# A change to a kernel

A Trainium2 kernel in raw Bass. Each change is traced through the code before it is run; then its result is given, and at the end why.

## The inputs

From the reference program:

~~~python
D_MODEL = 1024
BATCH = 1
SEQ = 256
DEPTH = 2
N_MIXERS = 2
Q_BLOCK = 128
ROPE_THETA = 10000.0
NORM_EPS = 1e-6
DIFF_HEAD_DIM = 64
DIFF_HEADS = D_MODEL // (2 * DIFF_HEAD_DIM)
DIFF_QK_WIDTH = DIFF_HEADS * 2 * DIFF_HEAD_DIM
DIFF_V_DIM = 2 * DIFF_HEAD_DIM
DIFF_V_WIDTH = DIFF_HEADS * DIFF_V_DIM
MLA_NOPE = 128
MLA_ROPE = 64
MLA_QK_DIM = MLA_NOPE + MLA_ROPE
MLA_V = 128
MLA_HEADS = D_MODEL // MLA_V
MLA_Q_LORA = 3 * D_MODEL // 8
MLA_KV_LORA = D_MODEL // 4
MLA_A_WIDTH = MLA_Q_LORA + MLA_KV_LORA + MLA_ROPE
N_GROUPS = 8
EXPERTS_PER_GROUP = 8
N_EXPERTS = N_GROUPS * EXPERTS_PER_GROUP
TOP_K = 2
EXPERT_FF = D_MODEL // 4
DEPTH_2 = 1
HEAD_DIM = 64
N_HEADS_SWA = D_MODEL // (2 * HEAD_DIM)
N_KV_SWA = max(1, N_HEADS_SWA // 4)
N_HEADS_FOX = D_MODEL // (2 * HEAD_DIM)
WINDOW = 128
BLOCK = 128
D_FF = ((8 * D_MODEL // 3 + 127) // 128) * 128
CONV_WIDTH = 3
EPS = 1e-6
NEG = -1e30
Q_A = N_HEADS_SWA * HEAD_DIM
KV_A = N_KV_SWA * HEAD_DIM
F_B = N_HEADS_FOX
def setup_inputs(seed=0):
    out = dict(first_inputs(seed))
    for name, value in second_inputs(seed + 1).items():
        if name != "x":
            out[name + "_2"] = value
    return out
def setup_inputs(seed=0):
    import zlib
    import numpy as np
    out = dict(_drawn_inputs(seed))
    spreads = {}
    factors = {'diff_lambda_k2': 4.106,
     'mla_q_a_norm': 5.603,
     'mla_kv_a_norm': 2.992,
     'mla_q_norm': 7.694,
     'mla_k_norm': 5.313,
     'moe_b_group': 3.882,
     'moe_b_expert': 3.93,
     'b_ada_2': 3.371,
     'g_attn_2': 7.717,
     'b_f_2': 3.42,
     'sinks_2': 170.309,
     'g_mlp_2': 4.803,
     'conv_b_2': 8.0}
    for name, (base, spread) in spreads.items():
        noise = np.random.default_rng([zlib.crc32(name.encode()), seed]).standard_normal(out[name].shape)
        drawn = base * np.exp(spread * noise) if base else spread * noise
        out[name] = __import__('jax').numpy.asarray(drawn.astype(out[name].dtype))
    for name, factor in factors.items():
        out[name] = (out[name] * factor).astype(out[name].dtype)
    return out
~~~

## The kernel

This version passes the check below. Parts that the changes do not touch are left out, as marked.

~~~python
import math
from contextlib import ExitStack
import numpy as np
import concourse.bass as bass
from concourse import mybir
ALU = mybir.AluOpType
ACT = mybir.ActivationFunctionType
F32 = mybir.dt.float32
I32 = mybir.dt.int32
AX = mybir.AxisListType.X
P = 128
S = 256
# ... lines 13 to 37 left out
HEADS = 8
# ... lines 39 to 74 left out
    diagonal, earlier = np.where(k <= q, q - k, FAR), np.where(q + P - k < WINDOW, q + P - k, FAR)
    dist = np.concatenate([diagonal, earlier, diagonal], 1)
    before = (np.arange(P)[:, None] < np.arange(P)[None, :]).astype(np.float32)
# ... lines 78 to 82 left out
def build(nc, t, out):
    with ExitStack() as ctx:
# ... lines 85 to 105 left out
        BC = sb("BC", [P, 10240])
# ... lines 107 to 112 left out
        for name, width in KEPT.items():
            at[name] = konst[:, offset:offset + width]
            offset += width
        ident, ones, before = at["ident"], at["ones"], at["before"]
        later = {}
        for name, width in LATER.items():
# ... lines 119 to 145 left out
        bank = [ctx.enter_context(nc.psum_tensor(f"bank{i}", [P, NB], F32)) for i in range(8)]
# ... lines 147 to 202 left out
        def norm_stage(tile_ready, gain, shift=None, extra=(), late_root=False, half_rows=None):
# ... lines 204 to 235 left out
            def turn(pe, tt):
                if late_root:
                    tile_ready(pe, tt)
                else:
                    pe.wait_ge(*scaled(tt + 1))
                rows = X if late_root else hn
                for c in range(DC):
                    i = nc.tensor.transpose(bank[4 + 2 * tt + c // 4][:, (c % 4) * P:(c % 4 + 1) * P],
                                            rows[:, tt, c:D:DC], ident)
                    if c % 4 == 3:
                        i.then_inc(turned.sem, 1)
# ... lines 247 to 268 left out
            st.square, st.root, st.scale, st.turn, st.evac, st.tile = square, root, scale, turn, evac, tile
# ... lines 270 to 272 left out
        def close_tensor(pe, products, norm):
            products.product(pe, 0)
            norm.turn(pe, 0)
# ... lines 276 to 316 left out
        def close_tensor_short(pe, products, norm, warm=0):
# ... lines 318 to 321 left out
            norm.turn(pe, 0)
# ... lines 323 to 327 left out
        class OutStage:
# ... lines 329 to 336 left out
            def turn_bank(self, tt, g):
                return bank[((2, 3), (5, 7))[tt][g]]
            def turn_heads(self, pe, tt, g, heads_ready):
                heads_ready(pe, tt, g)
                for k in range(4):
                    c = 4 * g + k
                    i = nc.tensor.transpose(self.turn_bank(tt, g)[:, k * P:(k + 1) * P], hn[:, tt, c * P:(c + 1) * P], ident)
                i.then_inc(self.turned.sem, 1)
            def evac_heads(self, eng, tt, g):
                eng.wait_ge(*self.turned(2 * tt + g + 1))
                dst = hT[:, 4 * g:4 * g + 4, tt * P:(tt + 1) * P]
                ps = self.turn_bank(tt, g)[:, :].rearrange("p (c s) -> p c s", c=4)
# ... lines 349 to 440 left out
        def project_stage(name, ready, lhs, blocks, evac, fold=None, sbanks=(0, 1, 2, 3), turn_next=None, parted=None,
                          column=None, second=None, amid=None):
            st = Stage()
            copied = shared("product_copied", TT * len(blocks))
# ... lines 445 to 448 left out
            def tensor(pe):
                for n, (w, parts) in enumerate(blocks):
                    if n >= 2:
                        pe.wait_ge(*copied(2 * (n - 1)))
# ... lines 453 to 492 left out
            def drain(eng):
                for n, (w, parts) in enumerate(blocks):
                    block_ready(eng, n)
                    for tt in range(TT):
                        evac(eng, n, tt, ps(n, tt)[:, 0:w]).then_inc(copied.sem, 1)
                    if fold:
                        fold(eng, n)
            st.tensor, st.drain, st.copied = tensor, drain, copied
# ... lines 501 to 510 left out
                        return a[:, 0:cn * wd].rearrange("p (c n) -> p c n", c=cn)
                    u = plan(view, src[:, c0:c0 + cn, col0 + n0:col0 + n0 + wd])
                    parts.append((u, view, cn, False))
                blocks.append((wd, parts))
            return blocks
        def turn_stage(name, ready, jobs, by=None, fill_ready=None, banks=(4, 5), signal="turn_done"):
            st = Stage()
            fills = jobs if isinstance(jobs[0], list) else [jobs[i:i + 2] for i in range(0, len(jobs), 2)]
            by_scalar = [f % 2 == 1 if by is None else f in by for f in range(len(fills))]
            turned, out_v, out_a = (shared(signal, len(fills)), shared("turn_out_v", by_scalar.count(False)),
                                    shared("turn_out_a", by_scalar.count(True)))
            def left(eng, f):
                (eng.wait_ge(*(out_a if by_scalar[f] else out_v)(by_scalar[0:f + 1].count(by_scalar[f]))))
            def tensor(pe, first=0, last=len(fills)):
                if first == 0:
                    ready(pe)
                for f in range(first, last):
                    if f >= len(banks):
                        left(pe, f - len(banks))
                    if fill_ready:
                        fill_ready(pe, f)
                    for k, (src, w, dst, scale) in enumerate(fills[f]):
                        for tt in range(TT):
                            i = nc.tensor.transpose(bank[banks[f % len(banks)]][0:w, k * S + tt * P:k * S + (tt + 1) * P],
                                                    src(tt), ident)
                    i.then_inc(turned.sem, 1)
            def evac(eng, scalar, first, last):
                for f, fill in enumerate(fills):
                    if by_scalar[f] != scalar or not first <= f < last:
                        continue
                    eng.wait_ge(*turned(f + 1))
                    for k, (src, w, dst, scale) in enumerate(fill):
                        ps = bank[banks[f % len(banks)]][0:w, k * S:(k + 1) * S]
                        if scalar and scale is not None:
                            i = nc.scalar.activation(dst, ps, ACT.Identity, scale=scale)
                        elif scalar:
                            i = nc.scalar.activation(dst, ps, ACT.Copy)
                        elif scale is not None:
                            i = nc.vector.tensor_scalar(dst, ps, scale, None, ALU.mult)
                        else:
                            i = nc.vector.tensor_copy(dst, ps)
                    i.then_inc((out_a if scalar else out_v).sem, 1)
            def vector(dve, first=0, last=len(fills)):
                evac(dve, False, first, last)
            def scalar(act, first=0, last=len(fills)):
                evac(act, True, first, last)
            def done(eng):
                eng.wait_ge(*out_v(by_scalar.count(False)))
                eng.wait_ge(*out_a(by_scalar.count(True)))
            st.tensor, st.vector, st.scalar, st.ready, st.left = tensor, vector, scalar, done, left
            return st
# ... lines 562 to 568 stand in the diff
            outs = 1 if mix else maps
            by_channel = out.by_channel
            scored, masked, maxed = (shared("head_scored", maps * items), shared("head_masked", maps * items),
                                     shared("head_maxed", TT * sink))
            exped, mixed, turned = (shared("head_exped", items), shared("head_mixed", items if mix or by_channel else 0),
                                    shared("head_turned", items))
            copied, summed, stored = (shared("head_copied", items), shared("head_summed", items),
                                      shared("head_stored", items))
            nmax, den, rden, dsink = (stat[:, a:a + 6].rearrange("p (b m) -> p b m", b=3) for a in (16, 24, 32, 40))
            turned_p = turned_in.rearrange("p (b s) -> p b s", b=3)
# ... lines 579 to 585 stand in the diff
                ready(pe)
                def score(i):
                    tt, h, w = place(i)
                    if i >= ahead:
                        pe.wait_ge(*masked(maps * (i - ahead + 1)))
                    if beside:
                        beside.keys_ready(pe, i)
                    if head_turned:
                        head_turned(pe, i)
                    for m in range(maps):
                        pairs = heads[h][0][m]
                        for j, (q, k) in enumerate(pairs):
                            x = nc.tensor.matmul(scores(i, m)[:, 0:w], q(tt), k(0, w), start=(j == 0),
                                                 stop=(j == len(pairs) - 1))
                        x.then_inc(scored.sem, 1)
# ... lines 601 to 611 stand in the diff
                    tt, h, w = place(i)
                    pe.wait_ge(*copied(i + 1))
                    if i >= 1:
                        pe.wait_ge(*stored(i))
                    dv_w = P // outs
                    if by_channel:
                        for j in range(tt + 1):
                            for m in range(outs):
                                x = nc.tensor.matmul(out_bank[m * dv_w:(m + 1) * dv_w, 0:P], heads[h][1](j, m),
                                                     turned_p[:, i % 3, m * w + j * P:m * w + (j + 1) * P],
                                                     start=(j == 0), stop=(j == tt))
                        x.then_inc(summed.sem, 1)
                        return
                    for m in range(outs):
                        for j in range(tt + 1):
                            x = nc.tensor.matmul(out_bank[:, m * dv_w:(m + 1) * dv_w],
                                                 turned_p[:, i % 3, m * w + j * P:m * w + (j + 1) * P], heads[h][1](j, m),
                                                 start=(j == 0), stop=(j == tt))
                    x.then_inc(summed.sem, 1)
                for i in range(ahead):
                    score(i)
                if filler:
# ... lines 634 to 643 stand in the diff
                        last_values.second_tile(pe, i)
                    if filler and i == HEADS - 1:
                        pe.wait_ge(*last_values.copied(TT))
                    if filler and i == HEADS + 2:
                        filler.bank_read(pe)
                    if beside:
                        beside.tensor(pe, i + 1)
                    out.tensor(pe, i, heads_out)
                    sum_v(i)
                out.tensor_end(pe, heads_out)
            def heads_out(eng, tt, g):
                if by_channel:
                    eng.wait_ge(*stored(HEADS * tt + g + 1))
                elif heads_ready:
                    heads_ready(eng, tt, g)
                else:
                    eng.wait_ge(*stored(HEADS * tt + 4 * g + 4))
            def vector(dve):
                def mask(i):
                    tt, h, w = place(i)
                    if i >= 3:
                        dve.wait_ge(*turned(i - 2))
                    for m in range(maps):
                        over_scale = bias(i, m, dve)
                        dve.wait_ge(*scored(maps * i + m + 1))
                        nc.vector.tensor_tensor_reduce(
                            out=SC[:, i % 3, m, 0:w], in0=scores(i, m)[:, 0:w], in1=over_scale, scale=-scale,
                            scalar=3e38, op0=ALU.add, op1=ALU.min, accum_out=nmax[:, i % 3, m:m + 1]).then_inc(masked.sem, 1)
                    if h < sink:
                        dve.wait_ge(*masked(maps * (i + 1)))
                        dv.done(nc.vector.tensor_tensor(nmax[:, i % 3, :], nmax[:, i % 3, :], nsink[:, 2 * h:2 * h + 2],
                                                        ALU.min))
                        nc.vector.tensor_tensor(dsink[:, i % 3, :], nmax[:, i % 3, :], nsink[:, 2 * h:2 * h + 2],
                                                ALU.subtract).then_inc(maxed.sem, 1)
                def weigh(i):
                    tt, h, w = place(i)
                    dve.wait_ge(*exped(i + 1))
                    if h < sink:
                        dv.done(nc.vector.tensor_tensor(den[:, i % 3, :], den[:, i % 3, :], dsink[:, i % 3, :], ALU.add))
                    if i >= 3 and not by_channel:
                        dve.wait_ge(*stored(i - 2))
                    dv.done(nc.vector.reciprocal(rden[:, i % 3, 0:maps], den[:, i % 3, 0:maps]))
                    if by_channel:
                        for m in range(maps):
                            x = nc.vector.tensor_scalar(SC[:, i % 3, m, 0:w], SC[:, i % 3, m, 0:w],
                                                        rden[:, i % 3, m:m + 1], None, ALU.mult)
                        x.then_inc(mixed.sem, 1)
                    if mix:
                        dv.done(nc.vector.scalar_tensor_tensor(out=rden[:, i % 3, 1:2], in0=rden[:, i % 3, 1:2],
                                                               scalar=lam[:, 3:4], in1=den[:, i % 3, 0:1],
                                                               op0=ALU.mult, op1=ALU.mult))
                        nc.vector.scalar_tensor_tensor(out=SC[:, i % 3, 0, 0:w], in0=SC[:, i % 3, 1, 0:w],
                                                       scalar=rden[:, i % 3, 1:2], in1=SC[:, i % 3, 0, 0:w],
                                                       op0=ALU.mult, op1=ALU.add).then_inc(mixed.sem, 1)
                def store(i):
                    tt, h, w = place(i)
                    dve.wait_ge(*summed(i + 1))
                    dst = hn[:, tt, h * P:(h + 1) * P]
                    if by_channel:
                        x = nc.vector.tensor_copy(dst, out_bank[:, 0:P])
                    elif outs == 1:
                        x = nc.vector.tensor_scalar(dst, out_bank[:, 0:P], rden[:, i % 3, 0:1], None, ALU.mult)
                    else:
                        x = nc.vector.tensor_tensor(dst.rearrange("p (m d) -> p m d", m=2),
                                                    out_bank[:, 0:P].rearrange("p (m d) -> p m d", m=2),
                                                    rden[:, i % 3, :].unsqueeze(2).broadcast_to([P, 2, P // 2]), ALU.mult)
                    x.then_inc(stored.sem, 1)
                mask(0)
                if last_turned:
                    last_turned(dve, 0)
                mask(1)
                if last_turned:
                    last_turned(dve, 1)
                weigh(0)
                for i in range(items):
                    if i >= 1:
                        store(i - 1)
                    if by_channel and i + 1 < items:
                        weigh(i + 1)
                    if i + 2 < items:
                        mask(i + 2)
                    if not by_channel and i + 1 < items:
                        weigh(i + 1)
                    if beside:
                        beside.vector(dve, i)
                    out.vector(dve, i)
                store(items - 1)
                out.vector_end(dve)
            def scalar(act):
                def exps(i):
                    tt, h, w = place(i)
                    if h < sink:
                        act.wait_ge(*maxed(sink * tt + h + 1))
                    for m in range(maps):
                        if h >= sink:
                            act.wait_ge(*masked(maps * i + m + 1))
                        x = nc.scalar.activation(SC[:, i % 3, m, 0:w], SC[:, i % 3, m, 0:w], ACT.Exp, scale=-1.0,
                                                 bias=nmax[:, i % 3, m:m + 1], accum_out=den[:, i % 3, m:m + 1])
                    if h < sink:
                        x = nc.scalar.activation(dsink[:, i % 3, :], dsink[:, i % 3, :], ACT.Exp)
                    x.then_inc(exped.sem, 1)
                def copy(i):
                    tt, h, w = place(i)
# ... lines 747 to 758 stand in the diff
                        last_values.copy(act, 1)
                    if filler and i == HEADS:
                        filler.scalar(act)
                    if beside:
                        beside.scalar(act, i)
                    if squares and i >= 1:
                        act.wait_ge(*stored(i))
                        squares(act, i - 1)
                    out.scalar(act, i)
                if squares:
                    act.wait_ge(*stored(items))
                    squares(act, items - 1)
            def done(eng):
                eng.wait_ge(*stored(items))
            st.tensor, st.vector, st.scalar, st.ready, st.masked = tensor, vector, scalar, done, masked
            st.scored = scored
            return st
        n_loaded = [0]
        def start_sync(sp):
            def ld(dst, src, signal=loaded):
                sp.dma_start(dst, src).then_inc(signal.sem, 16)
                if signal is loaded:
                    n_loaded[0] += 16
            x = t["x"][0].rearrange("(t p) d -> p t d", p=P)
            ld(X[:, 0, :], x[:, 0, :], x_in[0])
            view, src = units[0][0:2]
            ld(view(slot(0))[:, 0:2, :], src[:, 0:2, :], first_half_in)
            ld(gains[:, 0, :, :], t["attn_norm"].rearrange("l (p c) -> p l c", c=DC), first)
            ld(view(slot(0))[:, 2:4, :], src[:, 2:4, :], unit_full[0])
            load_unit(sp, 1)
            ld(X[:, 1, :], x[:, 1, :], x_in[1])
            for u in range(2, 4):
                load_unit(sp, u)
            ld(gains[:, 1, :, :], t["ffn_norm"].rearrange("l (p c) -> p l c", c=DC))
            ld(konst[:, P:], t["constants"][:, P:sum(KEPT.values())])
            ld(BC[:, 384:384 + ROT], t["diff_q_norm"][0].partition_broadcast(P))
            ld(BC[:, 448:448 + ROT], t["diff_k_norm"][0].partition_broadcast(P))
            for k, name in enumerate(("q1", "k1", "q2", "k2")):
                ld(BC[:, k * ROT:(k + 1) * ROT], t["diff_lambda_" + name][0].partition_broadcast(P))
            ld(ccol, t["c_2"].rearrange("a (p c) -> p (a c)", c=DC))
            ld(subln, t["diff_subln"].rearrange("a p -> p a"))
            ld(sinks, t["sinks_2"].partition_broadcast(P))
            ld(qk_gain[:, 0, :], t["mla_q_norm"][0, NOPE:MLA_QK].partition_broadcast(P))
            ld(qk_gain[:, 1, :], t["mla_k_norm"][0, NOPE:MLA_QK].partition_broadcast(P))
            ld(mla_gain[:, 0:3], t["mla_q_a_norm"].rearrange("a (p c) -> p (a c)", c=3))
            ld(mla_gain[:, 3:5], t["mla_kv_a_norm"].rearrange("a (p c) -> p (a c)", c=2))
            ld(mla_gain[:, 5:6], t["mla_q_norm"][0:1, 0:NOPE].rearrange("a p -> p a"))
            ld(mla_gain[:, 6:7], t["mla_k_norm"][0:1, 0:NOPE].rearrange("a p -> p a"))
            for layer in range(2):
                ld(router_b[:, layer, 0:GROUPS], t["moe_b_group"][layer].partition_broadcast(P))
                ld(router_b[:, layer, GROUPS:], t["moe_b_expert"][layer].partition_broadcast(P))
# ... lines 810 to 864 left out
        def values_left(eng):
            eng.wait_ge(*p1.copied(2 * len(in_blocks)))
            eng.wait_ge(*last_values.copied(1))
# ... lines 868 to 870 left out
        def square_qk(act, n):
            if n >= 4:
                return
            for tt in range(TT):
                j = 2 * n + tt
                act.wait_ge(*p1.copied(j + 1))
# ... lines 877 to 879 left out
        p1 = project_stage("p1", n1.tile, lambda c, tt: hT[:, c, tt * P:(tt + 1) * P], in_blocks, copy_qkv,
                           square_qk, turn_next=lambda pe: n1.turn(pe, 1), parted=first_half_in, column=n1.column)
# ... lines 882 to 923 left out
        class Conditioning:
            def __init__(self, g, at_bank, spread=DC):
                self.g, self.bank, self.units, self.spread = g, bank[at_bank], [], spread
                self.copied, self.stored = shared("mod_copied", 1), shared("mod_stored", 16)
# ... lines 928 to 958 left out
            def scalar(self, act):
# ... lines 960 to 962 left out
                nc.scalar.activation(modrow[:, :], self.bank[:, :], ACT.Copy).then_inc(self.copied.sem, 1)
                act.wait_ge(*self.copied(1))
                act.dma_start(mod_dram[self.g * UNIT:(self.g + 1) * UNIT].rearrange("(q n) -> q n", q=4),
                              modrow[0:P:32, :]).then_inc(self.stored.sem, 16)
            def bank_read(self, eng):
                eng.wait_ge(*self.copied(1))
# ... lines 969 to 972 left out
        class LastValues:
            def __init__(self):
                src = w_in.rearrange("(p c) n -> p c n", c=DC)
                self.units = [take(RING + EXTRA + 1 + g, self.view, src[:, 4 * g:4 * g + 4, 3072 - NB:3072]) for g in range(2)]
                self.first, self.copied = shared("head_summed", 1), shared("product_copied", TT)
# ... lines 978 to 983 left out
            def first_tile(self, pe):
                pe.wait_ge(*p1.copied(2 * 4))
# ... lines 986 to 995 left out
            def copy(self, act, tt):
                if tt == 0:
                    act.wait_ge(*self.first(1))
                else:
                    act.wait_ge(*done_with(self.units[1]))
                nc.scalar.activation(v_rows[:, tt, NB:D], bank[2][:, :], ACT.Copy,
                                     scale=n1.rstd[:, tt:tt + 1]).then_inc(self.copied.sem, 1)
# ... lines 1003 to 1044 left out
        a1 = attention_stage("a1", a1_ready, [diff_head(h) for h in range(HEADS)], ROT ** -0.5, causal_bias, o1,
                             filler=cond1, mix=True, squares=sub_squares, scores_first=True, head_turned=a1_head_turned,
                             heads_ready=lambda eng, tt, g: eng.wait_ge(*n_out(2 * tt + g + 1)))
        def moe(layer, name, x_ready, x_free, rows_free, slots_free, early, after_norm=None,
# ... lines 1049 to 1146 left out
            def tensor(pe):
# ... lines 1148 to 1155 left out
                nrm.turn(pe, 1)
# ... lines 1157 to 1587 left out
            def sync(sp):
# ... lines 1589 to 1630 left out
                ring_first = list(range(4, 4 + early))
# ... lines 1632 to 1645 left out
                for m in range(4 + early, KEPT_SLOTS):
# ... lines 1647 to 1715 left out
        def latent_scalar(act, k):
            a, b = a_parts[k]
            act.wait_ge(*pa.copied(2 * k + 2))
# ... lines 1719 to 1721 left out
        pa = project_stage("pa", n2.tile, hT_lhs, square_units(t["mla_w_a"][0], A_WIDTH), copy_a, latent_scalar,
                           turn_next=lambda pe: n2.turn(pe, 1), column=n2.column, amid=lambda pe: t3.tensor(pe, 0, 2))
# ... lines 1724 to 1734 left out
        t3 = turn_stage("t3", lambda pe: pe.wait_ge(*pa.copied(2)),
                        [q_turns[0:2], q_turns[2:], kv_turns], by=(),
                        fill_ready=lambda pe, f: pe.wait_ge(*pa.copied(2 if f < 2 else 4)))
# ... lines 1738 to 1764 left out
        def q_left(pe, tt):
            t3.ready(pe)
            pe.wait_ge(*pq.copied(6))
        def last_q_left(pe):
            pe.wait_ge(*pq.copied(8))
# ... lines 1770 to 1780 left out
        def heads_scalar(act, j):
            x, qk, n = l_items[j]
            act.wait_ge(*l_pe(2))
            act.wait_ge(*(pkv if qk else pq).copied(2 * n + 2))
# ... lines 1785 to 1824 left out
                nc.vector.tensor_tensor(t2_[:, :, :, 0:32], rope[:, :, :, 32:64], sn[:, :, :, 0:32], ALU.mult)
                dv.done(nc.vector.tensor_tensor(t2_[:, :, :, 32:64], rope[:, :, :, 0:32], sn[:, :, :, 32:64], ALU.mult))
                dv.done(nc.vector.tensor_tensor(t1_, t1_, t2_, ALU.add))
                if j >= 1:
                    scale_heads(j - 1)
            scale_heads(len(l_items) - 1)
        nopeT = BC[:, 0:16 * S].rearrange("p (h k s) -> p h k s", h=HEADS, k=2)
        peT = BC[:, 16 * S:32 * S].rearrange("p (h k s) -> p h k s", h=HEADS, k=2)
        l_order = [(0, 0), (0, 1), (1, 0), (0, 2), (1, 1), (0, 3), (1, 2), (0, 4), (1, 3), (0, 5), (1, 4), (0, 6), (1, 5), (0, 7),
                   (1, 6), (1, 7)]
        l_jobs = []
        for k, h in l_order:
            x = (q_l, k_l)[k]
            l_jobs.append((lambda tt, x=x, h=h: x[:, tt, h, 0:NOPE], P, nopeT[:, h, k, :], mla_gain[:, 5 + k:6 + k]))
            l_jobs.append((lambda tt, x=x, h=h: x[:, tt, h, NOPE:], ROT, peT[0:ROT, h, k, :], None))
        def l_normed(pe, f):
            k, h = l_order[f]
            pe.wait_ge(*l_qk(4 * k + h // L_HEADS + 1))
        t4 = turn_stage("t4", lambda pe: None, l_jobs, by=[f for f, (k, h) in enumerate(l_order) if k == 0 or h < 2],
                        fill_ready=l_normed, banks=(4, 5, 6, 7))
        K5, Q7, K6, K7 = (l_order.index(kh) for kh in ((1, 5), (0, 7), (1, 6), (1, 7)))
        def latents_tensor(pe):
            t4.tensor(pe, 0, 4)
            pe.wait_ge(*pkv.copied(8))
            cond2.tensor(pe, 4, 6)
            t4.tensor(pe, 4, 6)
            cond2.tensor(pe, 6, 8)
            t4.tensor(pe, 6)
        def latent_head_turned(pe, i):
            if i < HEADS:
                t4.left(pe, l_order.index((0, i)))
                t4.left(pe, l_order.index((1, i)))
            if i == 2:
                t4.left(pe, Q7)
                t4.left(pe, K5)
            if i == 3:
                t4.left(pe, K6)
            if i == HEADS - 1:
                cond2.bank_read(pe)
        def last_keys_turned(dve, k):
            t4.vector(dve, (K6, K7)[k], (K6, K7)[k] + 1)
        def rotary_zero_gpsimd(pool):
            m1.ready(pool, 1)
            pool.wait_ge(*n2.rooted(TT))
            nc.gpsimd.memset(BC[ROT:P, 16 * S:32 * S], 0.0).then_inc(pe_zeroed.sem, 1)
        def latents_ready(pe):
            pe.wait_ge(*pe_zeroed(1))
        def latent_head(h):
            pairs = [(lambda tt, x=x: x[:, h, 0, tt * P:(tt + 1) * P], lambda k0, k1, x=x: x[:, h, 1, k0:k1])
                     for x in (nopeT, peT)]
            return [pairs], lambda kt, m: v_l[:, kt, h, :]
# ... lines 1876 to 1882 stand in the diff
        first_half_2, second_half_2 = scored_by(a2, 1, HEADS + 3), scored_by(a2, 1, 2 * HEADS - 1)
        m2 = moe(1, "m2", o2.ready, a2.ready, rows_turned,
                 [(0, first_half_2), (2, first_half_2), (1, second_half_2), (3, second_half_2)], 8, lambda pool: conditioning_gpsimd(pool),
                 lambda dve: conditioning_vector(dve))
        m2_units = (m2_base, m2_base + 3 * E)
        mod_in, mod_ready = sem("mod_in"), sem("mod_ready")
        b_cols = stat[:, 256:288].rearrange("p (k c) -> p k c", k=4)
        MOD = (0, 1, 3, 4)
        def load_columns(pool, k):
            m = MOD[k]
            pool.dma_start(modc[:, k, :], mod_dram[m * D:(m + 1) * D].rearrange("(p c) -> p c", c=DC)
                           ).then_inc(mod_in.sem, 16)
            pool.dma_start(b_cols[:, k, :], t["b_ada_2"][m * D:(m + 1) * D].rearrange("(p c) -> p c", c=DC)
                           ).then_inc(mod_in.sem, 16)
        def conditioning_gpsimd(pool):
            cond1.ready(pool)
            cond2.ready(pool)
            for k in range(3):
                load_columns(pool, k)
        def scale_column(k):
            dv.done(nc.vector.tensor_scalar(modc[:, 2 * k + 1, :], modc[:, 2 * k + 1, :], 1.0, None, ALU.add))
            return nc.vector.tensor_tensor(modc[:, 2 * k + 1, :], modc[:, 2 * k + 1, :], gains2[:, k, :], ALU.mult)
        def conditioning_vector(dve):
            dve.wait_ge(*mod_in(16 * 6))
            dv.done(nc.vector.tensor_tensor(modc[:, 0:3, :], modc[:, 0:3, :], b_cols[:, 0:3, :], ALU.add))
            scale_column(0).then_inc(mod_ready.sem, 1)
            dve.wait_ge(*mod_ready(1))
        def last_column_gpsimd(pool):
            cond3.ready(pool)
            load_columns(pool, 3)
        def last_column_vector(dve):
            dve.wait_ge(*mod_in(16 * 8))
            dv.done(nc.vector.tensor_tensor(modc[:, 3, :], modc[:, 3, :], b_cols[:, 3, :], ALU.add))
            scale_column(1).then_inc(mod_ready.sem, 1)
        n3 = norm_stage(m2.ready, modc[:, 1, :], shift=modc[:, 0, :], extra=[(mod_ready, 1)], half_rows=m2.half_rows)
        z = A[:, 0:TT * HYB_IN].rearrange("p (t n) -> p t n", t=TT)
        QA, KA, VA, QB, KB, VB, FB = 0, 512, 640, 768, 1280, 1792, 2304
        in_src = t["w_in_2"].rearrange("(p c) n -> p c n", c=DC)
        def wide_unit(a):
            return a.rearrange("p (c n) -> p c n", c=DC)
        def z_unit(col):
            return plan(wide_unit, in_src[:, :, col:col + 2 * P])
        z_blocks = square_units(t["w_in_2"], 264, col0=VB + 2 * P)
        kv_unit = z_unit(KA)
        z_blocks.append((P, [(kv_unit, lambda a: wide_unit(a)[:, :, P:], DC, True)]))
        z_at = (VB + 2 * P, VA)
        def copy_z(eng, n, tt, ps):
            return nc.scalar.activation(z[:, tt, z_at[n]:z_at[n] + ps.shape[1]], ps, ACT.Copy)
        pz = project_stage("pz", n3.tile, hT_lhs, z_blocks, copy_z, turn_next=lambda pe: n3.turn(pe, 1),
                           column=n3.column, sbanks=(2, 3, 0, 1))
# ... lines 1933 to 1938 left out
        class SplitValues:
            def __init__(self):
                self.unit = z_unit(VB)
                self.first, self.copied = shared("head_summed", 1), shared("product_copied", TT)
# ... lines 1943 to 1958 left out
            def copy(self, act, tt):
                if tt == 0:
                    act.wait_ge(*self.first(1))
                else:
                    act.wait_ge(*done_with(self.unit))
                nc.scalar.activation(z[:, tt, VB:VB + 2 * P], self.at(tt), ACT.Copy).then_inc(self.copied.sem, 1)
# ... lines 1965 to 1979 left out
        def channels_tensor(pe):
            for f in range(5):
                if f < 4:
                    pe.wait_ge(*pz.copied(2 if f < 2 else 4))
# ... lines 1984 to 1991 left out
        class ForgetKeys:
            def tensor(self, pe, i):
# ... lines 1994 to 2002 left out
                elif i == HEADS:
                    pe.wait_ge(*split_values.copied(TT))
            def scalar(self, act, i):
                if i == 0:
                    channels_evac(act, 5)
                if i == HEADS - 2:
                    split_values.copy(act, 1)
# ... lines 2010 to 2017 left out
        forget_keys = ForgetKeys()
        def channels_evac(eng, f):
            eng.wait_ge(*done_with(turned_units[f]))
            ps = channel_bank(f)
            copy = (lambda dst, src: nc.scalar.activation(dst, src, ACT.Copy)) if f % 2 else nc.vector.tensor_copy
            pairs = ps[:, :].rearrange("p (j s) -> p j s", j=2)
            if f == 0:
                for kv in range(2):
                    for side in range(2):
                        i = copy(kT[side * ROT:(side + 1) * ROT, kv, :], ps[kv * ROT:(kv + 1) * ROT, 0:S])
            elif f <= 4:
                i = copy(qT[:, 2 * (f - 1):2 * f, :], pairs)
            else:
                i = copy(kT[:, 2 * (f - 4):2 * (f - 4) + 2, :], pairs)
# ... lines 2032 to 2048 left out
        def forget_vector(dve):
            dve.wait_ge(*pz.copied(2))
# ... lines 2051 to 2092 left out
        def z_ready(pe):
            pe.wait_ge(*pz.copied(4))
            pe.wait_ge(*split_values.copied(1))
# ... lines 2096 to 2101 left out
                a, b = m * ROT, (m + 1) * ROT
                return [(lambda tt: qT[a:b, h, tt * P:(tt + 1) * P], lambda k_a, k_b: kT[a:b, k0, k_a:k_b])]
            def values(kt, m):
                at_col = VA + ROT * k0 if h < SWA_PAIRS else VB + P * (h - SWA_PAIRS) + ROT * m
                return z[:, kt, at_col:at_col + ROT]
            return [part(0), part(1)], values
        bias_ready = sem("bias_ready")
        pT3 = BC[:, 14 * S:20 * S]
        hbias = [a.rearrange("p (m s) -> p m s", m=2) for a in (BC[:, 20 * S:22 * S], pT[:, 0:2 * S], BC[:, 22 * S:24 * S])]
        def bias_gpsimd(pool):
            pool.wait_ge(*table3(32))
            for i in range(TT * HEADS):
                tt, h = i // HEADS, i % HEADS
                if i == SWA_PAIRS:
                    pool.wait_ge(*fx_out(16))
                if i >= 3:
                    pool.wait_ge(*a3.masked(2 * i - 4))
                for m in range(2):
                    b = hbias[i % 3][:, m, 0:P * (tt + 1)]
                    if h < SWA_PAIRS:
                        slope = ROT ** 0.5 * 2.0 ** (-8.0 * (2 * h + m + 1) / HEADS)
                        nc.gpsimd.tensor_scalar(b, dist[:, P * tt:P * tt + P * (tt + 1)], -slope, None,
                                                ALU.mult).then_inc(bias_ready.sem, 1)
                        continue
                    head = 2 * (h - SWA_PAIRS) + m
                    po.done(nc.gpsimd.tensor_scalar(b, fk[:, head, 0:P * (tt + 1)], -1.0, f_sum[:, tt, head:head + 1],
                                                    ALU.mult, ALU.add))
                    own = b[:, P * tt:P * (tt + 1)]
                    nc.gpsimd.tensor_tensor(own, own, at["causal"][:, P:S], ALU.add).then_inc(bias_ready.sem, 1)
        def bias3(i, m, dve):
            dve.wait_ge(*bias_ready(2 * i + m + 1))
            return hbias[i % 3][:, m, 0:P * (i // HEADS + 1)]
        gate_in = [sem("gate1_in"), sem("gate2_in")]
        gate_rows = [BC[:, 6144:6144 + D], A[:, 5632:5632 + D]]
        gate_bias = [BC[:, 7168:7168 + D], BC[:, 6144:6144 + D]]
        scratch = [(pT[:, 0:NB], A[:, 7568:7568 + NB]), (BC[:, 7168:7168 + NB], BC[:, 7680:7680 + NB])]
        g_fin = A[:, 0:D]
        fin_in = sem("fin_in")
        def gate_gpsimd(pool, k):
            m = (2, 5)[k]
            pool.dma_start(gate_rows[k], mod_dram[m * D:(m + 1) * D].partition_broadcast(P)).then_inc(gate_in[k].sem, 16)
            pool.dma_start(gate_bias[k], t["b_ada_2"][m * D:(m + 1) * D].partition_broadcast(P)).then_inc(gate_in[k].sem, 16)
        def gate_vector(dve, k):
            dve.wait_ge(*gate_in[k](32))
            dv.done(nc.vector.tensor_tensor(gate_rows[k], gate_rows[k], gate_bias[k], ALU.add))
        def gated(k):
            def add(tt, n, ps):
                xs = X[:, tt, n * NB:(n + 1) * NB]
                product = scratch[k][n]
                dv.done(nc.vector.tensor_tensor(product, ps, gate_rows[k][:, n * NB:(n + 1) * NB], ALU.mult))
                return nc.vector.tensor_tensor(xs, xs, product, ALU.add)
# ... lines 2153 to 2159 stand in the diff
        up_src = t["w_up_2"].rearrange("(p c) n -> p c n", c=DC)
        down_src = t["w_down_2"].rearrange("(c p) n -> p c n", p=P)
        up_units = [[plan(lambda a: a.rearrange("p (c n) -> p c n", c=DC), up_src[:, :, c0 + j * 256:c0 + (j + 1) * 256])
                     for c0 in (DFF, 0)] for j in range(PAIRS)]
        down_units = [plan(lambda a: a.rearrange("p (c n) -> p c n", c=2), down_src[:, 2 * j:2 * j + 2, :])
                      for j in range(PAIRS)]
        hidT3 = BC[:, 0:FB_ * S].rearrange("p (b s) -> p b s", b=FB_)
        cw3 = BC[:, 5632:5632 + 4 * 2 * FB_].rearrange("p (k b) -> p k b", k=4)
        cw_rows = BC[0:2 * FB_, 9728:9728 + 4 * P].rearrange("p (k c) -> p k c", k=4)
        cw_in, cw_turned3, cw_out = sem("cw_in"), sem("cw_turned3"), shared("copied_by_vector", 1)
        raw = A[:, 2048:4096].rearrange("p (j h n) -> p j h n", j=2, h=2)
        yv = A[:, 4096:5120].rearrange("p (h b s) -> p h b s", h=2, b=2)
        ev = A[:, 5120:5632].rearrange("p (b s) -> p b s", b=2)
        up_copied, raw_used, g_conv, g_silu, hid3 = (sem("up_copied"), sem("raw_used"), sem("g_conv"), sem("g_silu"),
                                                    sem("hid3"))
        up_part, up_added = shared("gathered", 6 * (PAIRS - 1)), shared("tokens_v", 4 * (PAIRS - 1))
        up_third = shared("sum_rs", PAIRS - 1)
        up_formed = shared("sum_formed", 3 * (PAIRS - 1) + 1)
        token_sums = [hn[:, k // 2, k % 2 * NB:(k % 2 + 1) * NB].rearrange("p (c s) -> p c s", c=4) for k in range(4)]
        up_sums = [[spare_slots[:, k // 4, k % 4 * NB:(k % 4 + 1) * NB].rearrange("p (c f) -> p c f", c=4) for k in range(6)],
                   [a.rearrange("p (c f) -> p c f", c=4)
                    for a in (spare_slots[:, 1, 1024:1536], spare_slots[:, 1, 1536:2048], BC[:, 8192:8704], BC[:, 8704:9216],
                              A[:, 1024:1536], A[:, 1536:2048])]]
        up_thirds = [BC[:, a:a + 2 * NB].rearrange("p (h c f) -> p h c f", h=2, c=4) for a in (7168, 9216)]
        def two_rows(a):
            return a.rearrange("p (h s) -> p h s", h=2)
        flat_gtab = gtab[:, :, :, :, :].rearrange("p a b t d -> p (a b t d)")
        first_kept = [two_rows(flat_gtab[:, 0:S]), two_rows(flat_gtab[:, S:2 * S])]
        sum_u2, sum_u4, sum_u3 = two_rows(modrow[:, 0:S]), two_rows(modrow[:, S:2 * S]), two_rows(A[:, 6656:6656 + S])
        down_done, out_added = sem("down_done"), sem("out_added")
        down_formed = shared("sum_formed", PAIRS)
        weight_sums = [a.rearrange("p (k n) -> p k n", k=4) for a in (BC[:, 8192:10240], A[:, 2048:4096])]
        hidden_sums = pT[:, 0:2 * 3 * P].rearrange("p (b k s) -> p b k s", b=2, k=3)
        last_sums = A[:, 6912:6912 + 2 * P].rearrange("p (b s) -> p b s", b=2)
        part_sums = A[:, 7568:7568 + NB]
        P1, P2, P3, P4, P5, P6, P7 = (bank[b] for b in (5, 6, 0, 1, 2, 3, 4))
        def hidden_part(j, tt, c):
            return hidT3[:, 2 * j + c, tt * P:(tt + 1) * P]
        def weight_part(j, c, n):
            return units[down_units[j]][0](slot(down_units[j]))[:, c, n * NB:(n + 1) * NB]
        def form_sums(dve, j):
            unit_here(dve, down_units[j])
            dve.wait_ge(*hid3(j + 1))
            if j >= 2:
                dve.wait_ge(*down_done(j))
            t1s, t2s, t3s, t4s = (weight_sums[j % 2][:, k, :] for k in range(4))
            s1, s2, s3 = (hidden_sums[:, j % 2, k, :] for k in range(3))
            b11, b12, b21, b22 = (weight_part(j, c, n) for c in range(2) for n in range(2))
            a11, a12, a21, a22 = (hidden_part(j, tt, c) for tt in range(2) for c in range(2))
            nc.vector.tensor_tensor(t1s, b12, b11, ALU.subtract)
# ... lines 2210 to 2265 left out
        def mlp_tensor(pe):
# ... lines 2267 to 2279 left out
            for n in range(2):
# ... lines 2281 to 2283 left out
                for b in range(2):
                    if n == 1 and b == 1:
                        n4.turn(pe, 1)
# ... lines 2287 to 2558 left out
        def _(act):
# ... lines 2560 to 2565 left out
            last_values.copy(act, 0)
# ... lines 2567 to 2585 left out
            split_values.copy(act, 0)
# ... lines 2587 to 2623 left out
        def _(pe):
# ... lines 2625 to 2629 left out
            n1.turn(pe, 0)
# ... lines 2631 to 2675 left out
~~~

## The check

Each version is built for the chip and then run in the instruction-level simulator with its race detector on. The run must end, and the outputs must be finite and agree with the reference within bounds. A version can fail by a data race, a semaphore race, a deadlock, NaN or inf, wrong values, a read of memory that it has not written, or a refusal by the build. The simulator fills memory that was never written with NaN and refuses most reads of bytes that still belong to an earlier tile. The race detector takes semaphore waits and drains, with what follows from them, as order. Queue order serves between TensorE's matmuls and transposes, except in the row-tile case below; on another engine it does not order a compute instruction's write after an earlier compute instruction's read, whatever the distance. It also counts as data races, when nothing orders them, two engines on one PSUM bank and 32-partition quadrant, reads included; two matmuls from different row tiles of one tiling mode into one bank and quadrant; and two Pool instructions in which different Q7 cores both read or both write the same 16 partitions, the cores being counted from each operand's start partition. A wait on an engine's compute instruction covers its earlier compute instructions. Most reads of SBUF or PSUM bytes last written under another tensor's name are refused, padding included.

## Change 1, to the kernel above

~~~diff
--- before.py
+++ after.py
@@ -562,7 +562,7 @@
         SC = BC[:, 8192:8192 + 6 * S].rearrange("p (b m s) -> p b m s", b=3, m=2)
         def attention_stage(name, ready, heads, scale, bias, out, filler=None, mix=False, sink=0, squares=None,
                             turned_in=pT, heads_ready=None, beside=None, scores_first=False,
-                            head_turned=None, last_turned=None):
+                            head_turned=None, last_turned=None, turn_ahead=False):
             st = Stage()
             items = TT * HEADS
             maps = len(heads[0][0])
@@ -579,7 +579,8 @@
             def place(i):
                 return i // HEADS, i % HEADS, P * (i // HEADS + 1)
             ahead = 3 if maps == 1 else 2
-            turn_bank, out_bank = bank[4], bank[6]
+            turn_banks, out_bank = (bank[4], bank[7] if turn_ahead else bank[4]), bank[6]
+            early = 1 if turn_ahead else 0
             def scores(i, m):
                 return bank[(0, 1, 5)[i % 3] if maps == 1 else ((0, 1), (5, 7))[i % 2][m]]
             def tensor(pe):
@@ -601,11 +602,11 @@
                 def turn(i):
                     tt, h, w = place(i)
                     pe.wait_ge(*(mixed if mix or by_channel else exped)(i + 1))
-                    if i >= 1:
-                        pe.wait_ge(*copied(i))
+                    if i >= 1 + early:
+                        pe.wait_ge(*copied(i - early))
                     for m in range(outs):
                         for j in range(tt + 1):
-                            x = nc.tensor.transpose(turn_bank[:, m * w + j * P:m * w + (j + 1) * P],
+                            x = nc.tensor.transpose(turn_banks[i % 2][:, m * w + j * P:m * w + (j + 1) * P],
                                                     SC[:, i % 3, m, j * P:(j + 1) * P], ident)
                     x.then_inc(turned.sem, 1)
                 def sum_v(i):
@@ -634,10 +635,13 @@
                     filler.tensor(pe, DC - 1, DC)
                 if beside:
                     beside.tensor(pe, 0)
+                if turn_ahead:
+                    turn(0)
                 for i in range(items):
                     if scores_first and i + ahead < items:
                         score(i + ahead)
-                    turn(i)
+                    if i + early < items:
+                        turn(i + early)
                     if not scores_first and i + ahead < items:
                         score(i + ahead)
                     if filler and i < HEADS - 1:
@@ -747,12 +751,15 @@
                     act.wait_ge(*turned(i + 1))
                     if i >= 3:
                         act.wait_ge(*summed(i - 2))
-                    nc.scalar.activation(turned_p[:, i % 3, 0:outs * w], turn_bank[:, 0:outs * w],
+                    nc.scalar.activation(turned_p[:, i % 3, 0:outs * w], turn_banks[i % 2][:, 0:outs * w],
                                          ACT.Copy).then_inc(copied.sem, 1)
                 exps(0)
                 exps(1)
+                if turn_ahead:
+                    copy(0)
                 for i in range(items):
-                    copy(i)
+                    if i + early < items:
+                        copy(i + early)
                     if i + 2 < items:
                         exps(i + 2)
                     if filler and i == HEADS - 2:
@@ -1876,7 +1883,8 @@
         cond2.plan(5)
         o2 = OutStage(square_units(t["mla_w_out"][0], D, order="(c p)"), add_x)
         a2 = attention_stage("a2", latents_ready, [latent_head(h) for h in range(HEADS)], MLA_QK ** -0.5, causal_bias, o2,
-                             head_turned=latent_head_turned, last_turned=last_keys_turned)
+                             head_turned=latent_head_turned, last_turned=last_keys_turned,
+                             turn_ahead=True)
         m2_base = len(units)
         def rows_turned(eng):
             t4.ready(eng)
@@ -2153,7 +2161,7 @@
             return add
         o3 = OutStage(square_units(t["w_out_2"], D, order="(c p)"), gated(0), by_channel=True)
         a3 = attention_stage("a3", z_ready, [head_pair(h) for h in range(HEADS)], ROT ** -0.5, bias3, o3, sink=SWA_PAIRS,
-                             turned_in=pT3, beside=forget_keys)
+                             turned_in=pT3, beside=forget_keys, scores_first=True)
         n4 = norm_stage(o3.ready, modc[:, 3, :], shift=modc[:, 2, :], extra=[(mod_ready, 2)])
         FB_ = DFF // P
         PAIRS = FB_ // 2
~~~

### Trace

1. The hunks in order.
   - Signature: `attention_stage` gains `turn_ahead=False`.
   - Banks: `turn_bank` becomes `turn_banks`, which is (bank 4, bank 7) when ahead and (bank 4, bank 4) otherwise. `early` is 1 or 0.
   - `turn(i)`: waits `copied(i - early)` only from `i >= 1 + early`, and writes `turn_banks[i % 2]`.
   - PE loop: `turn(0)` is hoisted, then `turn(i + early)` runs in the loop.
   - ACT: `copy` reads `turn_banks[i % 2]`, `copy(0)` is hoisted, then `copy(i + early)` runs in the loop.
   - a2 gets `turn_ahead=True`.
   - a3 gets `scores_first=True`, so `score(i + 2)` goes before `turn(i)`.

2. Shapes in a2. `latent_head` returns one list of pairs, so maps = 1, ahead = 3, outs = 1. Scores use banks (0, 1, 5)[i % 3], sums use bank 6, turns use bank 4 (even items) and bank 7 (odd items). The largest turn is 256 fp32 columns, or 1 KiB, inside a 2 KiB bank. The transposes are fp32 into PSUM, which is legal.

3. Can slot reuse in steady state go wrong? `turn(2)` waits `copied(1)`, which is item 0, the previous user of bank 4. `turn(9)` waits `copied(8)`, item 7, the previous user of bank 7. `turn(15)` waits `copied(14)`, item 13. `copy(j)` waits `summed(j - 2)`, item j-3, the previous user of `turned_p` slot j % 3. `mask(i + 2)` waits `turned(i)`, item i-1, the previous user of that SC slot. All closed by those waits.

4. Does the reordering make a cycle in a2? For the middle trip i = 5:
   - PE runs `turn(6)`, which needs exped(7). ACT issues `exps(6)` in its trip 4, after `copy(5)`.
   - `exps(6)` needs masked(7), which DVE gives in its trip 4 after `store(3)`. `store(3)` needs `sum_v(3)`, PE trip 3.
   - `sum_v(5)` needs copied(6), i.e. `copy(5)`, ACT trip 4, and stored(5), i.e. `store(4)`, DVE trip 5. `store(4)` needs `sum_v(4)`, PE trip 4.

   Every dependency points to an earlier trip. On the last trip, `i + early < items` skips turn and copy 16. No cycle.

5. Who held bank 7 before a2? t4 was made with `banks=(4, 5, 6, 7)`, so fill f uses bank 4 + f % 4. From `l_order`: K5 = (1,5) is f = 12, bank 4. Q7 = (0,7) is f = 13, bank 5. K6 is f = 14, bank 6. K7 is f = 15, bank 7. The `by` list gives ACT the fills with k == 0 or h < 2, so K5, K6 and K7 are evacuated by DVE.

6. When is K7 evacuated? `last_keys_turned(dve, k)` runs `t4.vector` for K6 at k = 0 and K7 at k = 1. In the DVE code the order is `mask(0)`, `last_turned(dve, 0)`, `mask(1)`, `last_turned(dve, 1)`, `weigh(0)`. So K7's two reads of bank 7 (`tensor_scalar` on 128 x 256, then `tensor_copy` on 64 x 256) are issued after `mask(1)`, and they increment `out_v` to 6.

7. What does PE wait for before it writes bank 7? Its order is `score(0)`, `score(1)`, `score(2)`, `turn(0)`, then at i = 0 `turn(1)` and only then `score(3)`.
   - `score(2)` calls `latent_head_turned(pe, 2)`, which waits for Q7 and K5. The vector fills are f = 6, 8, 10, 12, 14, 15, so K5 means out_v 4. That covers bank 5 and bank 4, so `turn(0)` is safe.
   - K6 (out_v 5) is waited for in `score(3)`, which comes after `turn(1)`.
   - K7 (out_v 6) is waited for only in `score(7)`, through `t4.left(pe, l_order.index((1, i)))` at i = 7.
   - `turn(1)` itself waits exped(2). Its `copied` wait is skipped because 1 >= 2 is false.

8. Does exped(2) imply that K7 has been read? ACT's `exps(1)` waits masked(2), which is incremented by `mask(1)`. That instruction stands before K7's evacuation on DVE, and neither `exps(0)` nor `exps(1)` waits on `out_v`. After masked(2), ACT's `exps(1)` and then `turn(1)` run alongside DVE's K7 reads. The wait covers DVE's earlier instructions, not later ones. No order exists in the printed lines.

9. Could an omitted PE line before `a2.tensor` order it? K7's evacuation follows `mask(1)`, which waits scored(2) from `score(1)`, itself inside `a2.tensor`. A wait ahead of the stage for out_v 6 would hang, so it cannot be there. The PE lines between `score(1)` and `turn(1)` are all in view: a2 has no filler and no `beside`.

10. The conflict: PE transposes item 1 into bank 7, partitions 0-127, columns 0-127, while DVE may be reading K7 from the same bank and columns. This is a write over data not yet read, and also two engines on one bank and quadrant, which the Trainium skill's PSUM page says the hardware does not arbitrate: it raises a collision error. Formerly bank 7 was untouched by a2's own scores, turns and sums.

11. Bank 7 at the other end: `OutStage.turn_bank(1, 1)` is bank 7, but its `heads_out` waits `stored(16)` (no `heads_ready` is given for a2), after all turns and copies. Closed. The OutStage product banks are left out.

12. a3 with `scores_first`: maps = 2, early = 0, scores on (0, 1) and (5, 7), turns on bank 4. `score(i + 2)` waits masked(2(i + 1)), given by `mask(i)`, which DVE issues in trip i-2. `mask(i)` waits turned(i - 2), an earlier turn. `keys_ready` is left out, so its dependence on ACT work behind `copy(i)` cannot be traced. The verdict does not need it, since a3 runs after a2.

13. Weighing. The finding of steps 7 to 10 is met in a2's first trip and does not depend on timing: no wait joins K7's evacuation to `turn(1)`. Any trouble in a3 would come later and is unproven. The forecast is a data race on bank 7 between the transposes of `turn(1)` and DVE's evacuation of K7.

Verdict before the run: it fails with a data race (chance of passing: 4 in 100).

### Result

The version failed with a data race.

~~~text
PsumBankConflict: PSUM bank conflict (core 0): PE WRITE(bank7) and the earlier DVE READ(bank7) both use PSUM bank 7, partitions 0-31, and nothing orders them: the earlier instruction is DVE instruction #671 and engine PE is only synchronized with DVE instructions through #669.
Prior Instruction I-4895 : DVE TensorCopy out=[dt.float32@BC_set+7936:[[10240, 64], [1, 256]]] in=[dt.float32@bank7_set+256:[[512, 64], [1, 256]]]  update:S[turn_out_v]++1
Current Instruction I-8478 :  PE Matmult wait:S[head_exped]>=18 out=[dt.float32@bank7_set:[[512, 128], [1, 128]]] in=[dt.float32@konst_set:[[896, 128], [1, 128]], dt.float32@BC_set+8704:[[10240, 128], [1, 128]]] start_tensor_calc=True stop_tensor_calc=True is_transpose=True tile_size=(128, 128) tile_position=(0, 0)  update:S[head_turned]++1
~~~

## Trying a fix

Steps 5 to 8 found this fault. The DVE read is K7's second evacuation, `tensor_copy` of columns 256 to 511; the PE write is `turn(1)`, whose `head_exped` wait of 18 is a1's 16 plus 2. PE knows DVE only through #669, while K7's `turn_out_v` increment belongs to #671.

~~~diff
--- before.py
+++ after.py
@@ -603,4 +603,6 @@
                     tt, h, w = place(i)
                     pe.wait_ge(*(mixed if mix or by_channel else exped)(i + 1))
+                    if turn_ahead and i == 1:
+                        turn_ahead(pe)
                     if i >= 1 + early:
                         pe.wait_ge(*copied(i - early))
@@ -1885,5 +1887,5 @@
         a2 = attention_stage("a2", latents_ready, [latent_head(h) for h in range(HEADS)], MLA_QK ** -0.5, causal_bias, o2,
                              head_turned=latent_head_turned, last_turned=last_keys_turned,
-                             turn_ahead=True)
+                             turn_ahead=lambda pe: t4.left(pe, K7))
         m2_base = len(units)
         def rows_turned(eng):
~~~

`turn(1)` now waits for `out_v` 6, which covers both K7 reads; later turns into bank 7 follow it in queue order. DVE reaches K7 after `mask(1)`, needing only `score(1)` and t4's finished transposes, so no cycle arises. `score(3)` still guards bank 6 before `sum_v(0)`. The remaining risk is a fault the first stop hid: a3's `scores_first` beside the left-out `keys_ready` and `ForgetKeys` lines. It looks modest. Chance of passing: 85 in 100.

The patched version passed the check.

The pass confirms that K7's evacuation was the missing order. The patched version was not run on a chip. The patch cures the fault: `turn(1)` waits for the K7 reads, and both banks of `turn_ahead` stay. It gives up the overlap of that evacuation with `turn(1)` and the PE work queued behind it. The same wait could stand in `latent_head_turned` at i == 2. The a3 hunk was not tested alone.

## Why change 1 failed

The deciding rule is the check's: two engines on one bank and quadrant need an order, even on disjoint columns. The Trainium skill's PSUM page adds that hardware does not arbitrate and raises an error; overlap on a chip is possible, not run. Before the change, a2's scores, turns and sums used banks 0, 1, 5, 4 and 6, and `score(7)` had waited for K7 well before `turn_heads` for tt = 1, g = 1 wrote bank 7.

The trace in hindsight. Steps 6 to 8 decided it, and they hold.

Step 4 is false in "Every dependency points to an earlier trip": `sum_v(5)` in PE trip 5 waits stored(5) from `store(4)`, which stands in DVE trip 5. The chain still ends at PE trip 4, so no cycle follows.

Step 10's "same bank and columns" holds for K7's `tensor_scalar`; the reported `tensor_copy` reads columns 256 to 511.

Steps 11 and 12 left the OutStage product banks and `keys_ready` open. The patched version keeps `turn_ahead` and a3's `scores_first`, so neither fails the check there.

To carry over. When a stage starts using another PSUM bank, find the last access, read or write, that each other engine made to that bank before the stage's first access. Check that the first access's wait chain passes through that earlier access or a later compute instruction or drain on the same engine, not merely through an instruction before it.
